# Decoder layer: convolution, window and sparse attention, gated merge, convolutional feed-forward

A Trainium2 kernel in raw Bass, and a series of changes to it. Each change is traced through the code, then its result is given.

The kernel runs one decoder layer over 1024 prompt tokens and 32 sample tokens as 152 numbered projection jobs, alternating between two halves of `RAW`, `WHI` and `WLO`. For each job the sync queue loads a weight tile into `RAW`, the scalar engine rounds it into `WHI`, the vector engine writes the remainder into `WLO`, and the tensor engine accumulates high and low products in PSUM `group(k)`. `raw_full`, `hi_ready`, `lo_ready`, `job_done` and `taken` count these stages, and `following` prepares the next job's weights while the current job is consumed. Around the jobs, the vector engine selects keys with `max` and `match_replace`, the gated branches are summed through `MACC` into `T3`, and `X2` carries the residual through `w_out` and three feed-forward groups. `Steps` orders dependent instructions on one engine by marking each one and waiting for the count.

## The inputs

The reference program's inputs, by name, type and shape:

~~~text
x_prompt: float32 [1, 1024, 1024]
x_sample: float32 [1, 32, 1024]
state_conv_a: float32 [1, 1, 2, 512]
cache_swa_k: float32 [1, 1, 128, 2, 64]
cache_swa_v: float32 [1, 1, 128, 2, 64]
cache_dsa_k: float32 [1, 1, 128, 2, 64]
cache_dsa_v: float32 [1, 1, 128, 2, 64]
cache_idx_k: float32 [1, 1, 128, 64]
state_ffn_conv: float32 [1, 1, 2, 2816]
norm_mix: float32 [1, 1024]
w_in: float32 [1, 1024, 6468]
conv_a: float32 [1, 3, 512]
w_a_out: float32 [1, 512, 1024]
attn_sinks: float32 [1, 8]
w_swa_o: float32 [1, 512, 1024]
w_dsa_o: float32 [1, 512, 1024]
w_out: float32 [1, 1024, 1024]
norm_ffn: float32 [1, 1024]
w_gate: float32 [1, 1024, 2816]
w_up: float32 [1, 1024, 2816]
conv_ffn: float32 [1, 3, 2816]
w_down: float32 [1, 2816, 1024]
norm_final: float32 [1024]
~~~

## The kernel

This version passes the check below. Parts that the changes do not touch are left out, as marked.

~~~python
from contextlib import ExitStack, contextmanager
import concourse.bass as bass
from concourse import mybir
ALU = mybir.AluOpType
ACT = mybir.ActivationFunctionType
AX = mybir.AxisListType
F32 = mybir.dt.float32
F32R = mybir.dt.float32r
P = 128
D = 1024
KT = D // P
SEQ, DEC = 1024, 32
TOK = SEQ + DEC
BANK = 512
NB = 3
PIECE = TOK // NB
NT = SEQ // P
D_CONV = 512
CT = D_CONV // P
HD = 64
NH, NKV = 8, 2
NJ = NH // NKV
PAST = 128
CHUNK = 64
TOPK, TOPK_S = 256, (PAST + DEC) // 4
IDXH = 4
D_FF = 2816
FT = D_FF // P
FFN_GROUPS = (8, 8, 6)
EPS = 1e-6
NEG = -1e30
TAKEN = -3.0e38
SCALE = HD ** -0.5
C_AB, C_AC, C_AX = 0, 512, 1024
C_QB, C_KB, C_VB = 1536, 2048, 2176
C_QC, C_KC, C_VC = 2304, 2816, 2944
C_QI, C_KI, C_WI = 3072, 3328, 3392
C_G = 3396
J_IDX = 0
J_A = J_IDX + 4
J_GA = J_A + 3 * CT
J_B = J_GA + 2 * KT
J_GB = J_B + NJ + 2
J_C = J_GB + 2 * KT
J_GC = J_C + NJ + 2
J_WO = J_GC + 2 * KT
J_FFN = []
J_DOWN = []
_n = J_WO + KT
for _g in FFN_GROUPS:
    J_FFN.append(_n)
    J_DOWN.append(_n + 2 * _g)
    _n += 2 * _g + KT
J_END = _n
V_NORM, V_CA, V_CF = 0, KT, KT + 3 * CT
V_ROWS = V_CF + 3 * FT
S_CA, S_CF = 0, 2 * CT
S_ROWS = S_CF + 2 * FT
N_CA, N_CF = 0, 4 * CT
N_COLS = N_CF + 4 * FT
SEL = [i for i in range(NT) if (i + 1) * P > TOPK]
SEL_AT = {}
_at = 0
for _i in SEL:
    SEL_AT[_i] = _at
    _at += (_i + 1) * P
SEL_COLS = _at
def rows_of(i):
    return P if i < NT else DEC
def apart(eng):
    eng.nop(nofuse=True)
class Steps:
    def __init__(self, eng, sem):
        self.eng, self.sem, self.n, self.marked = eng, sem, 0, 0
    def mark(self, instruction):
        instruction.then_inc(self.sem, 1)
        self.n, self.marked = self.n + 1, self.marked + 1
        return instruction
    def wait(self):
        self.eng.wait_ge(self.sem, self.n)
    @contextmanager
    def loop(self, i, count, per):
        start, marked = self.n, self.marked
        self.n = i * per + start
        yield
        assert self.marked - marked == per, (self.marked - marked, per)
        self.n = start + count * per
def build(nc, ins, outs):
    with ExitStack() as ctx:
        def sem(name):
            return ctx.enter_context(nc.semaphore(name))
        base = (nc.sbuf_base + 63) // 64 * 64
        UNIT = 4 * TOK
        def place(name, shape, dt, units, extra=0):
            return nc.alloc_sbuf_tensor_at(name, shape, dt, offset=base + int(units * UNIT) + extra)
        H_HI = place("h_hi", [P, KT, TOK], F32R, 0)
        X2 = place("residual", [P, KT, TOK], F32, 0)
        H_LO = place("h_lo", [P, KT, TOK], F32R, 8)
        G_HI = place("h2_hi", [P, KT, TOK], F32R, 8)
        Y = place("y", [P, 3, D], F32, 8)
        NF = place("norm_final_rows", [P, D], F32, 8, 3 * 4 * D)
        YJ = place("y_squares", [P, D], F32, 8, 4 * 4 * D)
        MACC = place("merge_sum", [P, KT, TOK], F32, 16)
        M_HI = place("merged_hi", [P, KT, TOK], F32R, 16)
        F_HI = place("ffn_hi", [P, KT, TOK], F32R, 16)
        XIN = place("x_rows", [P, 3, D], F32, 16)
        HN = place("h_rows", [P, 2, D], F32, 16, 3 * 4 * D)
        NG = place("norm_mix_rows", [P, D], F32, 16, 5 * 4 * D)
        XJ = place("x_squares", [P, D], F32, 16, 6 * 4 * D)
        A_HI = place("a_hi", [P, CT, TOK], F32R, 24)
        A_LO = place("a_lo", [P, CT, TOK], F32R, 28)
        QI = place("idx_q", [P, 2, TOK], F32, 24)
        KI = place("idx_k", [P, TOK], F32, 26)
        WIT = place("idx_w", [IDXH, TOK], F32, 27)
        QKV = place("q_k_v", [P, NJ + 2, TOK], F32, 24)
        O_HI = place("attn_hi", [P, NJ, TOK], F32R, 24)
        O_LO = place("attn_lo", [P, NJ, TOK], F32R, 30)
        G_LO = place("h2_lo", [P, KT, TOK], F32R, 24)
        MASK = place("key_mask", [P, SEL_COLS], F32, 34)
        V = place("v_rows", [P, NT + 1, P], F32, 38)
        S_SB = place("scores", [P, 2, D], F32, 38, 4608)
        PT = place("probs_t", [P, 4, BANK], F32, 38, 4608 + 8192)
        KI_ROWS = place("idx_k_rows", [P, NT + 1, HD], F32, 38, 4608 + 8192)
        M_LO = place("merged_lo", [P, KT, TOK], F32R, 34)
        F_LO = place("ffn_lo", [P, KT, TOK], F32R, 34)
        V_IN = place("vector_rows", [P, P], F32, 34)
        S_IN = place("state_rows", [P, P], F32, 34, 512)
        T0 = place("t0", [P, TOK + 4], F32, 42)
        T1 = place("t1", [P, TOK + 4], F32, 42, 4256)
        U = place("conv_in", [P, TOK + 4], F32, 42, 2 * 4256)
        T3 = place("t3", [P, TOK + 4], F32, 42, 3 * 4256)
        K_ROWS = place("k_rows", [P, NT + 1, P], F32, 42, 4096)
        KS = place("sample_k", [P, PAST + DEC], F32, 42, 8704)
        KC = place("cache_k_rows", [P, P], F32, 42, 8704 + 640)
        VC = place("cache_v_rows", [P, P], F32, 42, 8704 + 1152)
        QS = place("sample_q", [P, 2, P], F32, 42, 8704 + 1664)
        OSB = place("attn_rows", [P, BANK], F32, 42, 8704 + 2688)
        WS = place("sample_idx_w", [IDXH, P], F32, 42, 8704 + 2688)
        wbase = 42 * UNIT + 4 * 4256
        RAW = place("w_raw", [P, 2, KT, P], F32, 0, wbase)
        WHI = place("w_hi", [P, 2, KT, P], F32R, 0, wbase + 8192)
        WLO = place("w_lo", [P, 2, KT, P], F32R, 0, wbase + 16384)
        top = wbase + 24576
        fixed = {}
        def keep(name, cols, rows=P):
            nonlocal top
            fixed[name] = place(name, [rows, cols], F32, 0, top)
            top += (4 * cols + 31) // 32 * 32
            return fixed[name]
        IDENT = keep("ident", P)
        ONES = keep("ones", 1)
        VEC = keep("vectors", V_ROWS + S_ROWS)
        NEW = keep("new_states", N_COLS)
        MASK0 = keep("mask_causal", 2 * P)
        MASKW = keep("mask_window", 2 * P)
        MASK_S = keep("mask_sample", PAST + DEC)
        WI = keep("idx_w_rows", IDXH * (NT + 1))
        SINK = keep("sinks", NH)
        SINK_S = keep("sinks_sample", NKV)
        TOP8 = keep("top8", 8)
        STAT = keep("softmax_stats", 2 * 6 * NH)
        SS = keep("norm_stats", 4 * 12)
# ... lines 163 to 165 left out
        def vec(row):
            return VEC[:, row:row + 1]
        def vec_at(i, row):
            return VEC[:, bass.ds(i + row, 1)]
        PS = ctx.enter_context(nc.psum_tensor("ps", [P, 8, BANK], F32))
        raw_full = [sem("raw_full0"), sem("raw_full1")]
        hi_ready, lo_ready = sem("hi_ready"), sem("lo_ready")
        job_done = sem("job_done")
        taken = [sem("taken0"), sem("taken1")]
        x_in = [sem(f"x_in{k}") for k in range(3)]
        misc_in, x_sq, x_var, x_pow, x_rstd, h_rows, h_t, h_hi, h_lo = (
            sem(n) for n in ("misc_in", "x_sq", "x_var", "x_pow", "x_rstd", "h_rows", "h_t", "h_hi", "h_lo"))
        const_ready, tables_t, tables_ready = sem("const_ready"), sem("tables_t"), sem("tables_ready")
        pool_step, vector_step = sem("pool_step"), sem("vector_step")
        rows_t, rows_out = sem("rows_t"), sem("rows_out")
        side_in = [sem("side_in_idx"), sem("side_in_b"), sem("side_in_c")]
        stored = [sem("stored_idx"), sem("stored_b"), sem("stored_c")]
        staged = sem("staged")
        idx_s, idx_relu, idx_sum = sem("idx_s"), sem("idx_relu"), sem("idx_sum")
        a_sum, a_hi, a_lo = sem("a_sum"), sem("a_hi"), sem("a_lo")
        sum_ready, m_hi, m_lo = sem("sum_ready"), sem("m_hi"), sem("m_lo")
        s_done, masked, negated, exp_done = sem("s_done"), sem("masked"), sem("negated"), sem("exp_done")
        pt_done, pt_act, pt_dve, pv_done = sem("pt_done"), sem("pt_act"), sem("pt_dve"), sem("pv_done")
        sink_shift, sink_exp, o_rows, o_t = sem("sink_shift"), sem("sink_exp"), sem("o_rows"), sem("o_t")
        o_hi, o_lo = sem("o_hi"), sem("o_lo")
        xr_in = [sem("xr_in0"), sem("xr_in1")]
        xr_t, xr_out = sem("xr_t"), sem("xr_out")
        g_hi, g_lo, res_sq, ssq_sum = sem("g_hi"), sem("g_lo"), sem("res_sq"), sem("ssq_sum")
        ss_done, ss_var, ss_pow, ss_rstd, rb_done, rb_ready = (
            sem(n) for n in ("ss_done", "ss_var", "ss_pow", "ss_rstd", "rb_done", "rb_ready"))
        conv_out, silu_done, silu_scaled, f_hi, f_lo = (
            sem(n) for n in ("conv_out", "silu_done", "silu_scaled", "f_hi", "f_lo"))
        y_t, y_sq, y_var, y_pow, y_rstd, y_ready = (
            sem(n) for n in ("y_t", "y_sq", "y_var", "y_pow", "y_rstd", "y_ready"))
        nf_in = sem("nf_in")
        state_t, state_out = sem("state_t"), sem("state_out")
        y_out = [sem(f"y_out{k}") for k in range(3)]
        states_out = sem("states_out")
        w_in = ins["w_in"][0].rearrange("(k p) n -> p k n", p=P)
        w_a = ins["w_a_out"][0].rearrange("(k p) n -> p k n", p=P)
        w_b = ins["w_swa_o"][0].rearrange("(g j d) n -> g d j n", g=NKV, d=HD)
        w_c = ins["w_dsa_o"][0].rearrange("(g j d) n -> g d j n", g=NKV, d=HD)
        w_o = ins["w_out"][0].rearrange("(k p) n -> p k n", p=P)
        w_g = ins["w_gate"][0].rearrange("(k p) n -> p k n", p=P)
        w_u = ins["w_up"][0].rearrange("(k p) n -> p k n", p=P)
        w_d = ins["w_down"][0].rearrange("(k p) n -> p k n", p=P)
        def x_rows(i):
            return ins["x_prompt"][0, i * P:(i + 1) * P, :] if i < NT else ins["x_sample"][0]
        def group(k, rows=P):
            return PS[0:rows, NB * k:NB * k + NB, 0:PIECE]
        def tokens(ap):
            return ap.rearrange("p (b n) -> p b n", b=NB)
        def tile_at(buf, j):
            return buf[:, bass.ds(j, 1), :].rearrange("p a (b n) -> p (a b) n", b=NB)
# ... lines 220 to 248 left out
        def walk(kind, c0, q0, u0):
            c, q = c0, q0
            for u, unit in enumerate(units(kind)):
                for col in range(len(unit["heads"])):
                    yield dict(c=c, col=col, unit=unit, u=u0 + u, q=q, last=col + 1 == len(unit["heads"]))
                    c += 1
                    q += len(unit["chunks"])
        WINDOW = list(walk("window", 0, 0, 0))
        SPARSE = list(walk("sparse", len(WINDOW), WINDOW[-1]["q"] + len(WINDOW[-1]["unit"]["chunks"]),
                           NT + 1))
        for h, former in zip((WINDOW + SPARSE)[2:], WINDOW + SPARSE):
            h["q_before"] = former["q"] + len(former["unit"]["chunks"])
        def pt_wait(eng, q):
            eng.wait_ge(pt_dve if q % 2 else pt_act, q // 2 + 1)
        R_IDX_C, R_IDX_W, R_IDX_K = 0, 1, 2
        R_B_C, R_B_V, R_B_K = 5, 6, 9
        R_C_C, R_C_V, R_C_K = 10, 11, 14
        TRIPLES = [(0, 4), (4, 8), (8, 9)]
        block = ctx.enter_context(nc.Block())
        @block.sync
        def _(sp):
            for i in range(NT + 1):
                if i >= 3:
                    sp.wait_ge(h_rows, i - 2)
                    sp.wait_ge(x_sq, i - 2)
                sp.dma_start(XIN[0:rows_of(i), i % 3, :], x_rows(i)).then_inc(x_in[i % 3], 16)
                if i == 1:
                    sp.dma_start(RAW[:, 0, 0:4, :], w_in[:, 0:4, C_QI:C_QI + P]).then_inc(raw_full[0], 16)
                    sp.dma_start(RAW[:, 0, 4:8, :], w_in[:, 4:8, C_QI:C_QI + P]).then_inc(raw_full[0], 16)
            def free(n0, i, k):
                sp.wait_ge(lo_ready, n0 + 2 * i + k - 1)
                apart(sp)
            def load(k, dst_src):
                for dst, src in dst_src:
                    sp.dma_start(dst, src).then_inc(raw_full[k], 16)
            def plain(k, src, tiles=KT):
                half = tiles // 2
                return [(RAW[:, k, 0:half, :], src[:, 0:half]), (RAW[:, k, half:tiles, :], src[:, half:tiles])]
            def columns(w, at, width=P):
                return w[:, :, at:at + width]
            load(1, plain(1, columns(w_in, C_QI + P)))
            free(J_IDX, 1, 0)
            load(0, [(RAW[:, 0, :, a * HD:(a + 1) * HD], columns(w_in, C_KI, HD)) for a in range(2)])
            free(J_IDX, 1, 1)
            load(1, [(RAW[:, 1, 0:4, 0:IDXH], w_in[:, 0:4, C_WI:C_WI + IDXH]),
                     (RAW[:, 1, 4:8, 0:IDXH], w_in[:, 4:8, C_WI:C_WI + IDXH])])
            with sp.Fori(0, CT // 2) as i:
                for m in range(6):
                    t, at = m // 3, (C_AB, C_AC, C_AX)[m % 3]
                    free(J_A + 2 * (m // 2), 3 * i, m % 2)
                    load(m % 2, plain(m % 2, w_in[:, :, bass.ds(i * (2 * P) + (at + t * P), P)]))
            def gate_loads(n0, gate, split):
                with sp.Fori(0, KT) as j:
                    free(n0, j, 0)
                    load(0, plain(0, w_in[:, :, bass.ds(j * P + (C_G + gate * D), P)]))
                    free(n0, j, 1)
                    load(1, split(j))
            def head_rows(w):
                return lambda j: [(RAW[HD * g:HD * (g + 1), 1, 0:NJ, :], w[g, :, :, bass.ds(j * P, P)])
                                  for g in range(NKV)]
            def attention_loads(n0, q, kv):
                with sp.Fori(0, NJ // 2) as i:
                    for k in range(2):
                        free(n0, i, k)
                        load(k, [(RAW[:, k, :, g * HD:(g + 1) * HD],
                                  w_in[:, :, bass.ds(i * (2 * HD) + (q + k * HD + g * NJ * HD), HD)])
                                 for g in range(NKV)])
                for k in range(2):
                    free(n0, NJ // 2, k)
                    load(k, plain(k, columns(w_in, kv[k])))
            gate_loads(J_GA, 0, lambda j: plain(1, w_a[:, :, bass.ds(j * P, P)], CT))
            attention_loads(J_B, C_QB, (C_KB, C_VB))
            gate_loads(J_GB, 1, head_rows(w_b))
            attention_loads(J_C, C_QC, (C_KC, C_VC))
            gate_loads(J_GC, 2, head_rows(w_c))
            free(J_WO, 0, 0)
            load(0, plain(0, columns(w_o, 0)))
            sp.wait_ge(m_lo, KT)
            for i in range(NT + 1):
                if i >= 2:
                    sp.wait_ge(xr_t, i - 1)
                buf = (T1, T3)[i % 2]
                sp.dma_start(buf[0:rows_of(i), 0:D], x_rows(i)).then_inc(xr_in[i % 2], 16)
            free(J_WO, 0, 1)
            load(1, plain(1, columns(w_o, P)))
            with sp.Fori(1, KT // 2) as i:
                for k in range(2):
                    free(J_WO, i, k)
                    load(k, plain(k, w_o[:, :, bass.ds(i * (2 * P) + k * P, P)]))
            f0 = 0
            for g, nf in enumerate(FFN_GROUPS):
                with sp.Fori(0, nf) as f:
                    free(J_FFN[g], f, 0)
                    load(0, plain(0, w_g[:, :, bass.ds(f * P + f0 * P, P)]))
                    free(J_FFN[g], f, 1)
                    load(1, plain(1, w_u[:, :, bass.ds(f * P + f0 * P, P)]))
                with sp.Fori(0, KT // 2) as i:
                    for k in range(2):
                        free(J_DOWN[g], i, k)
                        load(k, plain(k, w_d[:, f0:f0 + nf, bass.ds(i * (2 * P) + k * P, P)], nf))
                f0 += nf
            sp.wait_ge(job_done, J_DOWN[-1])
            sp.dma_start(NF[:, :], ins["norm_final"].rearrange("(a n) -> a n", a=1).broadcast_to([P, D])).then_inc(nf_in, 16)
            for i in range(NT + 1):
                sp.wait_ge(y_ready, i + 1)
                out = outs[0][0, i * P:(i + 1) * P, :] if i < NT else outs[1][0]
                sp.dma_start(out, Y[0:rows_of(i), i % 3, :]).then_inc(y_out[i % 3], 16)
            for k in range(3):
                sp.wait_ge(y_out[k], 16 * len(range(k, NT + 1, 3)))
        @block.gpsimd
        def _(pool):
            step = Steps(pool, pool_step)
            def load(dst, src, s):
                pool.dma_start(dst, src).then_inc(s, 16)
            load(NG[:, :], ins["norm_mix"].broadcast_to([P, D]), misc_in)
# ... lines 364 to 372 left out
            nc.gpsimd.affine_select(out=IDENT[:, :], in_=IDENT[:, :], compare_op=ALU.not_equal, fill=1.0,
                                    base=0, pattern=[[-1, P]], channel_multiplier=1).then_inc(const_ready, 1)
            nc.gpsimd.memset(ONES[:, :], 1.0).then_inc(const_ready, 1)
            for a in range(2):
                load(KC[:, a * HD:(a + 1) * HD], ins["cache_idx_k"][0, 0], side_in[0])
            def power(src, dst, ready, done, n):
                pool.wait_ge(ready, n)
                nc.gpsimd.tensor_tensor(dst, src[0], src[1], ALU.pow).then_inc(done, 1)
            def half(rows):
                return ss[0:rows, 3, 0:1]
# ... lines 383 to 389 left out
            def kv(d):
                return d.rearrange("t g d -> t (g d)")
            pool.wait_ge(job_done, J_B)
            load(KC[:, :], kv(ins["cache_swa_k"][0, 0]), side_in[1])
            load(VC[:, :], kv(ins["cache_swa_v"][0, 0]), side_in[1])
# ... lines 395 to 398 left out
            for new, o_p, o_s in ((K_ROWS, 3, 10), (V, 4, 11)):
                pool.dma_start(kv(outs[o_p][0, 0]), new[:, NT - 1, :]).then_inc(stored[1], 16)
                pool.dma_start(kv(outs[o_s][0, 0])[P - DEC:P, :], new[0:DEC, NT, :]).then_inc(stored[1], 16)
            pool.wait_ge(job_done, J_GB + 2)
            pool.wait_ge(stored[1], 16 * 6)
            load(KC[:, :], kv(ins["cache_dsa_k"][0, 0]), side_in[2])
# ... lines 405 to 415 left out
            for g, nf in enumerate(FFN_GROUPS):
                with pool.Fori(0, nf) as f:
                    pool.wait_ge(silu_done, f + (at + 1))
                    nc.gpsimd.tensor_tensor(T0[:, 0:TOK], T0[:, 0:TOK], T3[:, 0:TOK],
                                            ALU.mult).then_inc(silu_scaled, 1)
                at += nf
            for i in range(NT + 1):
# ... lines 423 to 435 left out
        def _(pe):
            def project(n0, i, k, hi, lo, tiles=KT, rows=P):
                pe.wait_ge(lo_ready, n0 + 2 * i + k + 1)
                if not (isinstance(i, int) and n0 + 2 * i == 0):
                    pe.wait_ge(taken[k], n0 // 2 + i)
                for t in range(tiles):
                    for w, x in ((WHI, hi), (WHI, lo), (WLO, hi)):
                        for b in range(NB):
                            last = nc.tensor.matmul(
# ... lines 445 to 447 left out
                                stop=t == tiles - 1 and w is WLO)
                last.then_inc(job_done, 1)
            def transpose(out, in_, s=None):
                r = in_.shape[0]
                p0 = in_.start_partition()
                last = nc.tensor.transpose(out, in_, IDENT[p0:p0 + r, p0:p0 + r])
                if s is not None:
                    last.then_inc(s, 1)
# ... lines 456 to 510 left out
            def gates(n0, hi, lo, tiles):
                with pe.Fori(0, KT) as j:
                    project(n0, j, 0, H_HI, H_LO)
                    project(n0, j, 1, hi, lo, tiles=tiles)
            gates(J_GA, A_HI, A_LO, CT)
            def row_groups(n0, side, r_c, r_v, k_tiles):
                pe.wait_ge(side_in[side], 32)
                pe.wait_ge(rows_out, r_c)
                transpose(PS[:, 6 + r_c % 2, 0:P], KC[:, :], rows_t)
                for k in range(2):
                    pe.wait_ge(taken[k], n0 // 2 + 3)
                r = r_v
                for src, triples in ((NJ + 1, TRIPLES), (NJ, k_tiles)):
                    for a, b in triples:
                        pe.wait_ge(rows_out, r - 1)
                        for i in range(a, b):
                            n = rows_of(i)
                            transpose(PS[0:n, 6 + r % 2, (i - a) * P:(i - a + 1) * P],
                                      QKV[:, src, i * P:i * P + n], rows_t if i == b - 1 else None)
                        r += 1
                pe.wait_ge(rows_out, r)
# ... lines 532 to 569 left out
            def ot(h):
                u = h["u"]
                pe.wait_ge(o_rows, u + 1)
                if u > 0:
                    pe.wait_ge(o_lo, u)
                count = 1 if h["unit"]["sample"] else NJ
                for j in range(count):
                    transpose(PS[:, 7, j * P:(j + 1) * P], OSB[:, j * P:(j + 1) * P],
                              o_t if j == count - 1 else None)
# ... lines 579 to 606 left out
            for k in range(2):
                pe.wait_ge(taken[k], J_WO // 2)
            for i in range(NT + 1):
                r = rows_of(i)
# ... lines 611 to 623 left out
            for g, nf in enumerate(FFN_GROUPS):
                first = 0
                if g == 0:
                    first = 1
                    project(J_FFN[0], 0, 0, G_HI, G_LO)
                    pe.wait_ge(ssq_sum, KT + 1)
                    for i in range(11):
                        last = nc.tensor.matmul(PS[0:96, 6, i:i + 1], T0[:, i * 96:(i + 1) * 96],
# ... lines 632 to 644 left out
                with pe.Fori(first, nf) as f:
                    project(J_FFN[g], f, 0, G_HI, G_LO)
                    project(J_FFN[g], f, 1, G_HI, G_LO)
                pe.wait_ge(f_lo, sum(FFN_GROUPS[:g + 1]))
                with pe.Fori(0, KT // 2) as i:
                    for k in range(2):
                        project(J_DOWN[g], i, k, F_HI, F_LO, tiles=nf)
# ... lines 652 to 655 left out
            for i in range(NT + 1):
                r = rows_of(i)
                if i >= 3:
                    pe.wait_ge(y_ready, i - 2)
                for j in range(KT):
                    transpose(PS[0:r, 2 * (i % 3) + j // 4, (j % 4) * P:(j % 4 + 1) * P],
                              X2[:, j, i * P:i * P + r], y_t if j == KT - 1 else None)
        @block.scalar
        def _(act):
            def copy(out, in_):
                return nc.scalar.activation(out, in_, ACT.Copy)
            def split(n0, i, k):
                act.wait_ge(raw_full[k], 32 * (n0 // 2 + i + 1))
                if not (isinstance(i, int) and n0 + 2 * i == 0):
                    act.wait_ge(job_done, n0 + 2 * i + k - 1)
                copy(WHI[:, k, :, :], RAW[:, k, :, :]).then_inc(hi_ready, 1)
            def following(n0, i, k):
                split(n0, i, 1) if k == 0 else split(n0, i + 1, 0)
            def done(n0, i, k):
                act.wait_ge(job_done, n0 + 2 * i + k + 1)
            for i in range(NT + 1):
                r = rows_of(i)
# ... lines 678 to 727 left out
            with act.Fori(0, CT // 2) as i:
                for m in range(6):
                    n0, k, t = J_A + 2 * (m // 2), m % 2, m // 3
                    following(n0, 3 * i, k)
                    done(n0, 3 * i, k)
                    if m % 3 == 0:
                        act.wait_ge(a_lo, 2 * i + t + 1)
                        copy(tokens(T0[:, 0:TOK]), group(k)).then_inc(taken[k], 1)
                    elif m % 3 == 1:
                        copy(tokens(T1[:, 0:TOK]), group(k)).then_inc(taken[k], 1)
                    else:
                        act.wait_ge(a_sum, 2 * i + t + 1)
                        apart(act)
                        copy(tile_at(A_HI, 2 * i + t), tokens(T1[:, 0:TOK])).then_inc(a_hi, 1)
            def gates(n0, merged=False):
                with act.Fori(0, KT) as j:
                    following(n0, j, 0)
                    done(n0, j, 0)
                    act.wait_ge(taken[1], n0 // 2 + j)
                    nc.scalar.activation(tokens(T0[:, 0:TOK]), group(0), ACT.Sigmoid).then_inc(taken[0], 1)
                    following(n0, j, 1)
                    if merged:
                        act.wait_ge(sum_ready, j + 1)
                        apart(act)
                        copy(tile_at(M_HI, j), tokens(T3[:, 0:TOK])).then_inc(m_hi, 1)
            gates(J_GA)
            def attention_jobs(n0):
                with act.Fori(0, NJ // 2 + 1) as i:
                    for k in range(2):
                        following(n0, i, k)
                        done(n0, i, k)
                        apart(act)
                        copy(tile_at(QKV, 2 * i + k), group(k)).then_inc(taken[k], 1)
            def row_groups(side, r_c, r_v, k_tiles):
                act.wait_ge(rows_t, r_c + 1)
                copy(KS[:, 0:PAST], PS[:, 6 + r_c % 2, 0:PAST]).then_inc(rows_out, 1)
                r = r_v
                for dst, triples in ((V, TRIPLES), (K_ROWS, k_tiles)):
                    for a, b in triples:
                        act.wait_ge(rows_t, r + 1)
                        if b - a == 2:
                            copy(dst[:, a, :], PS[:, 6 + r % 2, 0:P])
                            copy(dst[0:DEC, a + 1, :], PS[0:DEC, 6 + r % 2, P:2 * P]).then_inc(rows_out, 1)
                        else:
                            n = rows_of(a)
                            copy(dst[0:n, a:b, :],
                                 PS[0:n, 6 + r % 2, 0:(b - a) * P].rearrange("p (t d) -> p t d", d=P)
                                 ).then_inc(rows_out, 1)
                        r += 1
# ... lines 777 to 787 left out
            def pt_out(h):
                unit, q = h["unit"], h["q"]
                for chunk in unit["chunks"]:
                    if q % 2 == 0:
                        rows = unit["values"][chunk[0]][1]
                        act.wait_ge(pt_done, q + 1)
                        copy(PT[0:rows, q % 4, 0:len(chunk) * P],
                             PS[0:rows, 4, 0:len(chunk) * P]).then_inc(pt_act, 1)
                    q += 1
# ... lines 797 to 818 left out
            act.wait_ge(stored[2], 16 * 4)
            gates(J_GC, merged=True)
            for i in range(NT + 1):
                r = rows_of(i)
                act.wait_ge(xr_t, i + 1)
                copy(X2[:, :, i * P:i * P + r],
                     PS[:, 2 * (i % 3):2 * (i % 3) + 2, :].rearrange("p b (j t) -> p (b j) t", t=P)[:, :, 0:r]
                     ).then_inc(xr_out, 1)
            with act.Fori(0, KT // 2) as i:
                for k in range(2):
                    j = 2 * i + k
                    following(J_WO, i, k)
                    act.wait_ge(taken[k], J_WO // 2 + i + 1)
                    apart(act)
                    nc.scalar.activation(tile_at(G_HI, j), tile_at(X2, j), ACT.Copy,
                                         scale=vec_at(j, V_NORM)).then_inc(g_hi, 1)
                    act.wait_ge(ssq_sum, j + 1)
                    apart(act)
                    nc.scalar.activation(tokens(T1[:, 0:TOK]), tile_at(X2, j), ACT.Square).then_inc(res_sq, 1)
            def ffn(g, f, f0):
                following(J_FFN[g], f, 0)
                act.wait_ge(conv_out, f + (f0 + 1))
                nc.scalar.activation(T0[:, 0:SEQ], T1[:, 0:SEQ], ACT.Silu)
                nc.scalar.activation(T0[:, SEQ:TOK], T1[:, SEQ + 2:TOK + 2], ACT.Silu).then_inc(silu_done, 1)
                following(J_FFN[g], f, 1)
                act.wait_ge(taken[1], J_FFN[g] // 2 + f + 1)
                apart(act)
                copy(tile_at(F_HI, f), tokens(T0[:, 0:TOK])).then_inc(f_hi, 1)
            f0 = 0
            for g, nf in enumerate(FFN_GROUPS):
                if g == 0:
                    ffn(0, 0, 0)
                with act.Fori(1 if g == 0 else 0, nf) as f:
                    ffn(g, f, f0)
                last_group = g == len(FFN_GROUPS) - 1
                count = KT // 2
                with act.Fori(0, count - 1 if last_group else count) as i:
                    following(J_DOWN[g], i, 0)
                    following(J_DOWN[g], i, 1)
                if last_group:
                    following(J_DOWN[g], count - 1, 0)
                f0 += nf
            act.wait_ge(state_t, 1)
            copy(U[0:N_COLS, 0:P], PS[0:N_COLS, 6, 0:P]).then_inc(state_out, 1)
# ... lines 863 to 871 left out
        def _(dve):
            step = Steps(dve, vector_step)
            V_ = nc.vector
            def split(n0, i, k):
                dve.wait_ge(hi_ready, n0 + 2 * i + k + 1)
                V_.tensor_tensor(WLO[:, k, :, :], RAW[:, k, :, :], WHI[:, k, :, :].bitcast(F32),
                                 ALU.subtract).then_inc(lo_ready, 1)
            def following(n0, i, k):
                split(n0, i, 1) if k == 0 else split(n0, i + 1, 0)
            def done(n0, i, k):
                dve.wait_ge(job_done, n0 + 2 * i + k + 1)
            def rsqrt(rows, var, power, power_done, n):
                dve.wait_ge(power_done, n)
# ... lines 885 to 904 left out
            def h_low(i):
                r = rows_of(i)
                dve.wait_ge(h_hi, i + 1)
                src = PS[:, 2 * (i % 3):2 * (i % 3) + 2, :].rearrange("p b (j t) -> p (b j) t", t=P)[:, :, 0:r]
                V_.tensor_tensor(H_LO[:, :, i * P:i * P + r], src,
                                 H_HI[:, :, i * P:i * P + r].bitcast(F32), ALU.subtract).then_inc(h_lo, 1)
# ... lines 911 to 938 left out
            def score(i):
                return MASK[:, SEL_AT[i]:SEL_AT[i] + (i + 1) * P] if i < NT else MASK_S[:, :]
# ... lines 941 to 953 left out
                                                ALU.add).then_inc(idx_sum, 1)
                    c += 1
                if i < NT:
                    dve.wait_ge(idx_sum, c)
                    step.mark(V_.memset(s[0:CHUNK, n - CHUNK:n], NEG))
            step.wait()
            def select(i, rounds):
                s = score(i)
                for _ in range(rounds):
                    apart(dve)
                    step.mark(V_.max(TOP8[:, :], s))
                    step.wait()
                    apart(dve)
                    step.mark(V_.match_replace(s, TOP8[:, :], s, TAKEN))
                    step.wait()
            def to_mask(i):
                step.mark(V_.tensor_scalar(score(i), score(i), TAKEN, NEG, ALU.not_equal, ALU.mult))
                step.wait()
            def conv_input(k, other):
                full = 2 * PIECE
                V_.tensor_tensor(U[:, 2:2 + full].rearrange("p (b n) -> p b n", b=2),
                                 PS[:, NB * k:NB * k + 2, 0:PIECE],
                                 other[:, 0:full].rearrange("p (b n) -> p b n", b=2), ALU.mult)
                V_.tensor_tensor(U[:, 2 + full:2 + SEQ], PS[:, NB * k + 2, 0:SEQ - full],
                                 other[:, full:SEQ], ALU.mult)
                V_.tensor_tensor(U[:, SEQ + 4:TOK + 4], PS[:, NB * k + 2, SEQ - full:PIECE],
                                 other[:, SEQ:TOK], ALU.mult).then_inc(taken[k], 1)
            def states(t, width, at_state, at_new):
                old = VEC[:, V_ROWS + at_state:V_ROWS + at_state + 2 * width].rearrange("p (s t) -> p s t", s=2)
                new = NEW[:, at_new:at_new + 4 * width].rearrange("p (s t) -> p s t", s=4)
                V_.tensor_copy(new[:, 0:2, bass.ds(t, 1)], U[:, SEQ:SEQ + 2].unsqueeze(2))
                V_.tensor_copy(new[:, 2:4, bass.ds(t, 1)], U[:, TOK + 2:TOK + 4].unsqueeze(2))
                step.mark(V_.tensor_copy(U[:, SEQ + 2:SEQ + 4].unsqueeze(2), old[:, :, bass.ds(t, 1)]))
                step.wait()
            def convolve(taps, out):
                n = TOK + 2
                step.mark(V_.tensor_scalar(out[:, 0:n], U[:, 0:n], taps[0], None, ALU.mult))
                for w in (1, 2):
                    step.wait()
                    last = V_.scalar_tensor_tensor(out[:, 0:n], U[:, w:n + w], taps[w], out[:, 0:n],
                                                   ALU.mult, ALU.add)
                    if w == 1:
                        step.mark(last)
                return last
            V_.memset(U[:, 0:2], 0.0).then_inc(a_lo, 1)
            dve.wait_ge(tables_ready, 1)
            ROUNDS = TOPK // 8
            with dve.Fori(0, CT // 2) as i:
                with step.loop(i, CT // 2, 2 * (1 + 3) + 2 * 2 * (ROUNDS // 2)):
                    for m in range(6):
# ... lines 1004 to 1017 left out
                        V_.tensor_tensor(T1[:, SEQ:TOK], T3[:, SEQ + 2:TOK + 2], T0[:, SEQ:TOK],
                                         ALU.mult).then_inc(a_sum, 1)
                        dve.wait_ge(a_hi, 2 * i + t + 1)
                        V_.tensor_tensor(tile_at(A_LO, 2 * i + t), tokens(T1[:, 0:TOK]),
                                         tile_at(A_HI, 2 * i + t).bitcast(F32),
                                         ALU.subtract).then_inc(a_lo, 1)
            def gates(n0, mode, i, rounds, per):
                with dve.Fori(0, KT) as j:
                    with step.loop(j, KT, per):
                        following(n0, j, 0)
                        select(i, rounds)
                        following(n0, j, 1)
                        done(n0, j, 1)
                        dve.wait_ge(taken[0], n0 // 2 + j + 1)
                        gate = tokens(T0[:, 0:TOK])
                        acc = tile_at(MACC, j)
                        if mode == "first":
                            V_.tensor_tensor(acc, group(1), gate, ALU.mult).then_inc(taken[1], 1)
                        else:
                            V_.tensor_tensor(tokens(T1[:, 0:TOK]), group(1), gate, ALU.mult).then_inc(taken[1], 1)
                            dve.wait_ge(taken[1], n0 // 2 + j + 1)
                            out = acc if mode == "middle" else tokens(T3[:, 0:TOK])
                            last = V_.tensor_tensor(out, acc, tokens(T1[:, 0:TOK]), ALU.add)
                            if mode == "last":
                                last.then_inc(sum_ready, 1)
                                dve.wait_ge(m_hi, j + 1)
                                V_.tensor_tensor(tile_at(M_LO, j), tokens(T3[:, 0:TOK]),
                                                 tile_at(M_HI, j).bitcast(F32),
                                                 ALU.subtract).then_inc(m_lo, 1)
            def attention_jobs(n0, i):
                rounds = (ROUNDS - 2) // 3
                with dve.Fori(0, NJ // 2 + 1) as x:
                    with step.loop(x, NJ // 2 + 1, 2 * rounds):
                        following(n0, x, 0)
                        select(i, rounds // 2)
                        following(n0, x, 1)
                        select(i, rounds - rounds // 2)
                select(i, ROUNDS - 3 * rounds)
                to_mask(i)
            def stage(n0, r_c):
                for k in range(2):
                    dve.wait_ge(taken[k], n0 // 2 + 3)
                V_.tensor_copy(QS[:, 0, :].rearrange("p (j t) -> p j t", t=DEC),
                               QKV[:, 0:NJ, SEQ:TOK]).then_inc(staged, 1)
                dve.wait_ge(rows_out, r_c + 1)
                V_.tensor_copy(KS[:, PAST:PAST + DEC], QKV[:, NJ, SEQ:TOK]).then_inc(staged, 1)
# ... lines 1064 to 1099 left out
            def pt_out(h):
                unit, q = h["unit"], h["q"]
                for chunk in unit["chunks"]:
                    if q % 2 == 1:
                        rows = unit["values"][chunk[0]][1]
                        dve.wait_ge(pt_done, q + 1)
                        V_.tensor_copy(PT[0:rows, q % 4, 0:len(chunk) * P],
                                       PS[0:rows, 5, 0:len(chunk) * P]).then_inc(pt_dve, 1)
                    q += 1
# ... lines 1109 to 1157 left out
            dve.wait_ge(xr_out, NT + 1)
            V_.memset(T0[:, 0:TOK], 0.0).then_inc(ssq_sum, 1)
            V_.memset(U[:, 0:2], 0.0)
            with dve.Fori(0, KT // 2) as i:
                for k in range(2):
# ... lines 1163 to 1165 left out
                    V_.tensor_tensor(tile_at(X2, j), group(k), tile_at(X2, j), ALU.add).then_inc(taken[k], 1)
                    dve.wait_ge(taken[k], J_WO // 2 + i + 1)
                    dve.wait_ge(g_hi, j + 1)
                    V_.scalar_tensor_tensor(tile_at(G_LO, j), tile_at(X2, j), vec_at(j, V_NORM),
                                            tile_at(G_HI, j).bitcast(F32), ALU.mult,
                                            ALU.subtract).then_inc(g_lo, 1)
                    dve.wait_ge(res_sq, j + 1)
                    dve.wait_ge(ssq_sum, j + 1)
                    V_.tensor_tensor(T0[:, 0:TOK], T0[:, 0:TOK], T1[:, 0:TOK], ALU.add).then_inc(ssq_sum, 1)
            def second_norm():
                dve.wait_ge(ss_done, 1)
# ... lines 1177 to 1185 left out
            def ffn(g, f, f0):
                following(J_FFN[g], f, 0)
                if g == 0 and isinstance(f, int):
                    second_norm()
                done(J_FFN[g], f, 0)
                conv_input(0, T3)
                dve.wait_ge(taken[0], J_FFN[g] // 2 + f + 1)
                states(f + f0, FT, S_CF, N_CF)
                convolve([vec_at(f, V_CF + w * FT + f0) for w in range(3)], T1).then_inc(conv_out, 1)
                following(J_FFN[g], f, 1)
                done(J_FFN[g], f, 1)
                dve.wait_ge(silu_scaled, f + (f0 + 1))
                V_.tensor_tensor(tokens(T0[:, 0:TOK]), group(1), tokens(T0[:, 0:TOK]),
                                 ALU.mult).then_inc(taken[1], 1)
                dve.wait_ge(f_hi, f + (f0 + 1))
                V_.tensor_tensor(tile_at(F_LO, f), tokens(T0[:, 0:TOK]), tile_at(F_HI, f).bitcast(F32),
                                 ALU.subtract).then_inc(f_lo, 1)
            def down(g, i, k, more=True):
                if more:
                    following(J_DOWN[g], i, k)
                done(J_DOWN[g], i, k)
                j = 2 * i + k
                V_.tensor_tensor(tile_at(X2, j), group(k), tile_at(X2, j), ALU.add).then_inc(taken[k], 1)
            f0 = 0
            for g, nf in enumerate(FFN_GROUPS):
                if g == 0:
                    ffn(0, 0, 0)
                with dve.Fori(1 if g == 0 else 0, nf) as f:
                    if g == 0:
                        with step.loop(f - 1, nf - 1, 3):
                            ffn(g, f, f0)
                    else:
                        with step.loop(f, nf, 3):
                            ffn(g, f, f0)
                last_group = g == len(FFN_GROUPS) - 1
                with dve.Fori(0, KT // 2 - 1 if last_group else KT // 2) as i:
# ... lines 1222 to 1241 left out
_INS = ["x_prompt", "x_sample", "state_conv_a", "cache_swa_k", "cache_swa_v", "cache_dsa_k", "cache_dsa_v",
        "cache_idx_k", "state_ffn_conv", "norm_mix", "w_in", "conv_a", "w_a_out", "attn_sinks", "w_swa_o",
        "w_dsa_o", "w_out", "norm_ffn", "w_gate", "w_up", "conv_ffn", "w_down", "norm_final"]
_OUTS = [(1, SEQ, D), (1, DEC, D),
# ... lines 1246 to 1249 left out
def kernel(**inputs):
# ... lines 1251 to 1256 left out
    for name in _INS:
        a = _np.ascontiguousarray(inputs[name])
        arrays[f"in_{name}"] = a
        ins[name] = nc.dram_tensor(f"in_{name}", a.shape, _mybir.dt.from_np(a.dtype), kind="ExternalInput").ap()
    outs = [nc.dram_tensor(f"out_{i}", shape, _mybir.dt.float32, kind="ExternalOutput").ap()
# ... lines 1262 to 1266 left out
~~~

## The check

Each version is built for the chip and then run in the instruction-level simulator with its race detector on. The run must end, and the outputs must be finite and agree with the reference within bounds. A version can fail by a data race (a PSUM bank conflict among them), a semaphore race, a deadlock, NaN or inf, wrong values, a read of memory that it has not written, or a refusal by the build. The simulator fills memory that was never written with NaN and refuses most reads of bytes that still belong to an earlier tile.

## Change 1, to the kernel above

~~~diff
--- before.py
+++ after.py
@@ -67,8 +67,8 @@
 SEL_COLS = _at
 def rows_of(i):
     return P if i < NT else DEC
-def apart(eng):
-    eng.nop(nofuse=True)
+def apart(eng, sem):
+    eng.wait_ge(sem, 1)
 class Steps:
     def __init__(self, eng, sem):
         self.eng, self.sem, self.n, self.marked = eng, sem, 0, 0
@@ -176,7 +176,7 @@
         misc_in, x_sq, x_var, x_pow, x_rstd, h_rows, h_t, h_hi, h_lo = (
             sem(n) for n in ("misc_in", "x_sq", "x_var", "x_pow", "x_rstd", "h_rows", "h_t", "h_hi", "h_lo"))
         const_ready, tables_t, tables_ready = sem("const_ready"), sem("tables_t"), sem("tables_ready")
-        pool_step, vector_step = sem("pool_step"), sem("vector_step")
+        pool_step, vector_step, scalar_step = sem("pool_step"), sem("vector_step"), sem("scalar_step")
         rows_t, rows_out = sem("rows_t"), sem("rows_out")
         side_in = [sem("side_in_idx"), sem("side_in_b"), sem("side_in_c")]
         stored = [sem("stored_idx"), sem("stored_b"), sem("stored_c")]
@@ -193,8 +193,8 @@
         g_hi, g_lo, res_sq, ssq_sum = sem("g_hi"), sem("g_lo"), sem("res_sq"), sem("ssq_sum")
         ss_done, ss_var, ss_pow, ss_rstd, rb_done, rb_ready = (
             sem(n) for n in ("ss_done", "ss_var", "ss_pow", "ss_rstd", "rb_done", "rb_ready"))
-        conv_out, silu_done, silu_scaled, f_hi, f_lo = (
-            sem(n) for n in ("conv_out", "silu_done", "silu_scaled", "f_hi", "f_lo"))
+        conv_out, silu_done, silu_scaled, ffn_sum, f_hi, f_lo = (
+            sem(n) for n in ("conv_out", "silu_done", "silu_scaled", "ffn_sum", "f_hi", "f_lo"))
         y_t, y_sq, y_var, y_pow, y_rstd, y_ready = (
             sem(n) for n in ("y_t", "y_sq", "y_var", "y_pow", "y_rstd", "y_ready"))
         nf_in = sem("nf_in")
@@ -277,7 +277,7 @@
                     sp.dma_start(RAW[:, 0, 4:8, :], w_in[:, 4:8, C_QI:C_QI + P]).then_inc(raw_full[0], 16)
             def free(n0, i, k):
                 sp.wait_ge(lo_ready, n0 + 2 * i + k - 1)
-                apart(sp)
+                apart(sp, lo_ready)
             def load(k, dst_src):
                 for dst, src in dst_src:
                     sp.dma_start(dst, src).then_inc(raw_full[k], 16)
@@ -662,6 +662,7 @@
                               X2[:, j, i * P:i * P + r], y_t if j == KT - 1 else None)
         @block.scalar
         def _(act):
+            step = Steps(act, scalar_step)
             def copy(out, in_):
                 return nc.scalar.activation(out, in_, ACT.Copy)
             def split(n0, i, k):
@@ -737,7 +738,7 @@
                         copy(tokens(T1[:, 0:TOK]), group(k)).then_inc(taken[k], 1)
                     else:
                         act.wait_ge(a_sum, 2 * i + t + 1)
-                        apart(act)
+                        apart(act, a_sum)
                         copy(tile_at(A_HI, 2 * i + t), tokens(T1[:, 0:TOK])).then_inc(a_hi, 1)
             def gates(n0, merged=False):
                 with act.Fori(0, KT) as j:
@@ -748,7 +749,6 @@
                     following(n0, j, 1)
                     if merged:
                         act.wait_ge(sum_ready, j + 1)
-                        apart(act)
                         copy(tile_at(M_HI, j), tokens(T3[:, 0:TOK])).then_inc(m_hi, 1)
             gates(J_GA)
             def attention_jobs(n0):
@@ -756,7 +756,6 @@
                     for k in range(2):
                         following(n0, i, k)
                         done(n0, i, k)
-                        apart(act)
                         copy(tile_at(QKV, 2 * i + k), group(k)).then_inc(taken[k], 1)
             def row_groups(side, r_c, r_v, k_tiles):
                 act.wait_ge(rows_t, r_c + 1)
@@ -829,11 +828,11 @@
                     j = 2 * i + k
                     following(J_WO, i, k)
                     act.wait_ge(taken[k], J_WO // 2 + i + 1)
-                    apart(act)
+                    apart(act, taken[k])
                     nc.scalar.activation(tile_at(G_HI, j), tile_at(X2, j), ACT.Copy,
                                          scale=vec_at(j, V_NORM)).then_inc(g_hi, 1)
                     act.wait_ge(ssq_sum, j + 1)
-                    apart(act)
+                    apart(act, ssq_sum)
                     nc.scalar.activation(tokens(T1[:, 0:TOK]), tile_at(X2, j), ACT.Square).then_inc(res_sq, 1)
             def ffn(g, f, f0):
                 following(J_FFN[g], f, 0)
@@ -841,8 +840,8 @@
                 nc.scalar.activation(T0[:, 0:SEQ], T1[:, 0:SEQ], ACT.Silu)
                 nc.scalar.activation(T0[:, SEQ:TOK], T1[:, SEQ + 2:TOK + 2], ACT.Silu).then_inc(silu_done, 1)
                 following(J_FFN[g], f, 1)
-                act.wait_ge(taken[1], J_FFN[g] // 2 + f + 1)
-                apart(act)
+                act.wait_ge(ffn_sum, f + (f0 + 1))
+                apart(act, ffn_sum)
                 copy(tile_at(F_HI, f), tokens(T0[:, 0:TOK])).then_inc(f_hi, 1)
             f0 = 0
             for g, nf in enumerate(FFN_GROUPS):
@@ -960,10 +959,10 @@
             def select(i, rounds):
                 s = score(i)
                 for _ in range(rounds):
-                    apart(dve)
+                    apart(dve, vector_step)
                     step.mark(V_.max(TOP8[:, :], s))
                     step.wait()
-                    apart(dve)
+                    apart(dve, vector_step)
                     step.mark(V_.match_replace(s, TOP8[:, :], s, TAKEN))
                     step.wait()
             def to_mask(i):
@@ -1197,6 +1196,8 @@
                 dve.wait_ge(silu_scaled, f + (f0 + 1))
                 V_.tensor_tensor(tokens(T0[:, 0:TOK]), group(1), tokens(T0[:, 0:TOK]),
                                  ALU.mult).then_inc(taken[1], 1)
+                dve.wait_ge(taken[1], J_FFN[g] // 2 + f + 1)
+                V_.tensor_copy(TOP8[:, 0:1], ONES[:, 0:1]).then_inc(ffn_sum, 1)
                 dve.wait_ge(f_hi, f + (f0 + 1))
                 V_.tensor_tensor(tile_at(F_LO, f), tokens(T0[:, 0:TOK]), tile_at(F_HI, f).bitcast(F32),
                                  ALU.subtract).then_inc(f_lo, 1)
~~~

The change turns `apart` from a nop into a second wait on a named semaphore, drops it before the `M_HI` and `QKV` copies, and gates the `F_HI` copy on a new `ffn_sum`. Two things are to be checked: whether the `M_HI` and `QKV` copies build and stay behind `sum_ready` and `job_done` without a separator, and whether `ffn_sum` reaching its count implies the product in `T0` is complete.

`act.wait_ge(sum_ready, j + 1)` and `done(n0, i, k)` now stand directly in front of the copies into `tile_at(M_HI, j)` and `tile_at(QKV, 2 * i + k)`. The vector engine's `dve.wait_ge(a_hi, 2 * i + t + 1)` already stands so before the write to `tile_at(A_LO, 2 * i + t)`; both expressions become register operations. Each add into `T3` raises `sum_ready` once, so `j + 1` covers trip `j`. Each `project` raises `job_done` on its last matmul, and matmuls complete in program order (the Trainium skill, "TensorE: Matmul & The Clock Gate"). Both copies build and stay ordered.

The product in `T0` raises `taken[1]`. `J_FFN` is 84, 108 and 132, so its count is 42, 54 or 66 plus `f + 1`. The vector engine waits for exactly that count before the copy into `TOP8` that raises `ffn_sum`, once per tile. With `f0` at 0, 8 and 16, `f + (f0 + 1)` therefore implies a finished product.

Each `apart` left on `sp` and `act` asks for 1 behind a wait of at least 1 on the same semaphore, as in `free(J_IDX, 1, 0)`. On the vector engine the `step.wait()` behind the marked memsets of the scores stands before the first `select`, so `vector_step` has reached 1 there.

Verdict: it passes the check.

Result: the version passed the check.

## Change 2, to the kernel above

~~~diff
--- before.py
+++ after.py
@@ -176,7 +176,7 @@
         misc_in, x_sq, x_var, x_pow, x_rstd, h_rows, h_t, h_hi, h_lo = (
             sem(n) for n in ("misc_in", "x_sq", "x_var", "x_pow", "x_rstd", "h_rows", "h_t", "h_hi", "h_lo"))
         const_ready, tables_t, tables_ready = sem("const_ready"), sem("tables_t"), sem("tables_ready")
-        pool_step, vector_step = sem("pool_step"), sem("vector_step")
+        pool_step, vector_step, scalar_step = sem("pool_step"), sem("vector_step"), sem("scalar_step")
         rows_t, rows_out = sem("rows_t"), sem("rows_out")
         side_in = [sem("side_in_idx"), sem("side_in_b"), sem("side_in_c")]
         stored = [sem("stored_idx"), sem("stored_b"), sem("stored_c")]
@@ -193,8 +193,8 @@
         g_hi, g_lo, res_sq, ssq_sum = sem("g_hi"), sem("g_lo"), sem("res_sq"), sem("ssq_sum")
         ss_done, ss_var, ss_pow, ss_rstd, rb_done, rb_ready = (
             sem(n) for n in ("ss_done", "ss_var", "ss_pow", "ss_rstd", "rb_done", "rb_ready"))
-        conv_out, silu_done, silu_scaled, f_hi, f_lo = (
-            sem(n) for n in ("conv_out", "silu_done", "silu_scaled", "f_hi", "f_lo"))
+        conv_out, silu_done, silu_scaled, ffn_sum, f_hi, f_lo = (
+            sem(n) for n in ("conv_out", "silu_done", "silu_scaled", "ffn_sum", "f_hi", "f_lo"))
         y_t, y_sq, y_var, y_pow, y_rstd, y_ready = (
             sem(n) for n in ("y_t", "y_sq", "y_var", "y_pow", "y_rstd", "y_ready"))
         nf_in = sem("nf_in")
@@ -829,11 +829,9 @@
                     j = 2 * i + k
                     following(J_WO, i, k)
                     act.wait_ge(taken[k], J_WO // 2 + i + 1)
-                    apart(act)
                     nc.scalar.activation(tile_at(G_HI, j), tile_at(X2, j), ACT.Copy,
                                          scale=vec_at(j, V_NORM)).then_inc(g_hi, 1)
                     act.wait_ge(ssq_sum, j + 1)
-                    apart(act)
                     nc.scalar.activation(tokens(T1[:, 0:TOK]), tile_at(X2, j), ACT.Square).then_inc(res_sq, 1)
             def ffn(g, f, f0):
                 following(J_FFN[g], f, 0)
@@ -841,8 +839,7 @@
                 nc.scalar.activation(T0[:, 0:SEQ], T1[:, 0:SEQ], ACT.Silu)
                 nc.scalar.activation(T0[:, SEQ:TOK], T1[:, SEQ + 2:TOK + 2], ACT.Silu).then_inc(silu_done, 1)
                 following(J_FFN[g], f, 1)
-                act.wait_ge(taken[1], J_FFN[g] // 2 + f + 1)
-                apart(act)
+                act.wait_ge(ffn_sum, f + (f0 + 1))
                 copy(tile_at(F_HI, f), tokens(T0[:, 0:TOK])).then_inc(f_hi, 1)
             f0 = 0
             for g, nf in enumerate(FFN_GROUPS):
@@ -960,10 +957,8 @@
             def select(i, rounds):
                 s = score(i)
                 for _ in range(rounds):
-                    apart(dve)
                     step.mark(V_.max(TOP8[:, :], s))
                     step.wait()
-                    apart(dve)
                     step.mark(V_.match_replace(s, TOP8[:, :], s, TAKEN))
                     step.wait()
             def to_mask(i):
@@ -1197,6 +1192,8 @@
                 dve.wait_ge(silu_scaled, f + (f0 + 1))
                 V_.tensor_tensor(tokens(T0[:, 0:TOK]), group(1), tokens(T0[:, 0:TOK]),
                                  ALU.mult).then_inc(taken[1], 1)
+                dve.wait_ge(taken[1], J_FFN[g] // 2 + f + 1)
+                V_.tensor_copy(TOP8[:, 0:1], ONES[:, 0:1]).then_inc(ffn_sum, 1)
                 dve.wait_ge(f_hi, f + (f0 + 1))
                 V_.tensor_tensor(tile_at(F_LO, f), tokens(T0[:, 0:TOK]), tile_at(F_HI, f).bitcast(F32),
                                  ALU.subtract).then_inc(f_lo, 1)
~~~

The change deletes `apart` before the `G_HI`, `T1` square and `F_HI` activations and inside `select`, and gates the `F_HI` copy on a new `ffn_sum`. Two things are to be checked: whether the instructions in `select` and the looped activations build with their waits directly in front of them, and whether `ffn_sum` reaching its count implies that the product in `T0` is complete.

In `select`, `max` and `match_replace` use the fixed `TOP8` and `score(i)`, and only the wait values come from the loop. `G_HI`, the square and `F_HI` add loop-indexed addresses. The vector engine's `dve.wait_ge(g_hi, j + 1)` already stands directly before a write to `tile_at(G_LO, j)` with `vec_at(j, V_NORM)`, so a loop-valued wait in front of a loop-addressed instruction lowers to register operations.

A nop only waits for earlier instructions to be dispatched (the Trainium skill, "PSUM — Partial Sum Buffer"), so it gave no completion order. `step.wait()` after each mark orders `max` and `match_replace`; `taken[k]` at `38 + i + 1` covers `X2`; `ssq_sum` at `j + 1`, one memset plus `j` adds, frees `T1`. These places hold.

The product in `T0` raises `taken[1]` to `J_FFN[g] // 2 + f + 1`, with bases 42, 54 and 66. The vector engine waits for that count before the `TOP8` copy raises `ffn_sum`, once for each of 22 tiles. `f + (f0 + 1)` therefore implies that this tile's product is complete before `F_HI` reads it.

Verdict: it passes the check.

Result: the version passed the check.

## Change 3, to the kernel above

~~~diff
--- before.py
+++ after.py
@@ -193,8 +193,8 @@
         g_hi, g_lo, res_sq, ssq_sum = sem("g_hi"), sem("g_lo"), sem("res_sq"), sem("ssq_sum")
         ss_done, ss_var, ss_pow, ss_rstd, rb_done, rb_ready = (
             sem(n) for n in ("ss_done", "ss_var", "ss_pow", "ss_rstd", "rb_done", "rb_ready"))
-        conv_out, silu_done, silu_scaled, f_hi, f_lo = (
-            sem(n) for n in ("conv_out", "silu_done", "silu_scaled", "f_hi", "f_lo"))
+        conv_out, silu_done, silu_scaled, ffn_sum, f_hi, f_lo = (
+            sem(n) for n in ("conv_out", "silu_done", "silu_scaled", "ffn_sum", "f_hi", "f_lo"))
         y_t, y_sq, y_var, y_pow, y_rstd, y_ready = (
             sem(n) for n in ("y_t", "y_sq", "y_var", "y_pow", "y_rstd", "y_ready"))
         nf_in = sem("nf_in")
@@ -277,7 +277,6 @@
                     sp.dma_start(RAW[:, 0, 4:8, :], w_in[:, 4:8, C_QI:C_QI + P]).then_inc(raw_full[0], 16)
             def free(n0, i, k):
                 sp.wait_ge(lo_ready, n0 + 2 * i + k - 1)
-                apart(sp)
             def load(k, dst_src):
                 for dst, src in dst_src:
                     sp.dma_start(dst, src).then_inc(raw_full[k], 16)
~~~

The change declares a semaphore `ffn_sum` that nothing uses and removes the nop between the `lo_ready` wait in `free` and the weight load that follows. Two things are to be checked: whether the looped loads, with wait values and source offsets taken from the loop index, build without the nop, and whether every DMA into `RAW` still starts only after `lo_ready` has reached its count.

In the loops `free` waits for `n0 + 2 * i + k - 1`, and `load` then issues two DMAs into a fixed half of `RAW` from a source whose offset comes from the index. The second DMA of each pair already builds with such an offset and no nop in front. A loop-valued wait directly before a loop-addressed instruction also builds already: `dve.wait_ge(g_hi, j + 1)` before the write to `tile_at(G_LO, j)`. Wait values and offsets alike become register operations, so the loads build.

DMA engines do not wait on semaphores; the issuing sequencer does so before dispatch (the Trainium skill, "DMA: Bandwidth & Descriptors"). Both DMAs of job n are thus issued only once `lo_ready` has reached n - 1, from 1 for job 2 to 150 for job 151.

The vector engine raises `lo_ready` once per job, in order, so n - 1 covers job n - 2, the last user of that half. Its `split` first waits for `hi_ready`, so the scalar engine's read of `RAW` is finished too. The half is free before it is overwritten.

Verdict: it passes the check.

Result: the version passed the check.

## Change 4, on top of change 1

This one passes the check and is taken as given; later changes start from it.

~~~diff
--- before.py
+++ after.py
@@ -749,6 +749,7 @@
                     following(n0, j, 1)
                     if merged:
                         act.wait_ge(sum_ready, j + 1)
+                        apart(act, sum_ready)
                         copy(tile_at(M_HI, j), tokens(T3[:, 0:TOK])).then_inc(m_hi, 1)
             gates(J_GA)
             def attention_jobs(n0):
@@ -756,6 +757,7 @@
                     for k in range(2):
                         following(n0, i, k)
                         done(n0, i, k)
+                        apart(act, job_done)
                         copy(tile_at(QKV, 2 * i + k), group(k)).then_inc(taken[k], 1)
             def row_groups(side, r_c, r_v, k_tiles):
                 act.wait_ge(rows_t, r_c + 1)
~~~

## Change 5, on top of change 4

~~~diff
--- before.py
+++ after.py
@@ -843,7 +843,6 @@
                 nc.scalar.activation(T0[:, SEQ:TOK], T1[:, SEQ + 2:TOK + 2], ACT.Silu).then_inc(silu_done, 1)
                 following(J_FFN[g], f, 1)
                 act.wait_ge(ffn_sum, f + (f0 + 1))
-                apart(act, ffn_sum)
                 copy(tile_at(F_HI, f), tokens(T0[:, 0:TOK])).then_inc(f_hi, 1)
             f0 = 0
             for g, nf in enumerate(FFN_GROUPS):
@@ -961,10 +960,8 @@
             def select(i, rounds):
                 s = score(i)
                 for _ in range(rounds):
-                    apart(dve, vector_step)
                     step.mark(V_.max(TOP8[:, :], s))
                     step.wait()
-                    apart(dve, vector_step)
                     step.mark(V_.match_replace(s, TOP8[:, :], s, TAKEN))
                     step.wait()
             def to_mask(i):
~~~

The change removes the second wait, made by `apart`, before the `F_HI` copy and before both instructions in each round of `select`. Two things are to be checked: whether the `F_HI` copy, whose wait value and address both come from the loop index, builds and stays behind `ffn_sum`, and whether `vector_step` still orders each `max` and `match_replace` through `TOP8` and the score buffer.

`act.wait_ge(ffn_sum, f + (f0 + 1))` now stands directly before the copy into `tile_at(F_HI, f)`. The vector engine already has `dve.wait_ge(f_hi, f + (f0 + 1))` directly before the write to `tile_at(F_LO, f)`, with the same two expressions lowered to registers, so the form builds. The removed wait asked for 1, and `f + (f0 + 1)` runs from 1 to 22, so the remaining wait covers it. `ffn_sum` rises on the `TOP8` copy, which itself waits for `taken[1]` at `J_FFN[g] // 2 + f + 1`, the product's own increment. The copy stays behind the product in `T0`.

In `select`, `max` writes `TOP8` and is marked. `step.wait()` then holds the vector engine until `vector_step` counts it, before `match_replace` reads `TOP8` and rewrites the score buffer. A second mark and `step.wait()` close the round before the next `max` reads that buffer.

Inside `attention_jobs` each trip has 5 + 5 rounds, 20 marks, equal to `2 * rounds`, which `Steps.loop` asserts. Every count is exact without the wait for 1.

Verdict: it passes the check.

Result: the version passed the check.

## Change 6, on top of change 4

~~~diff
--- before.py
+++ after.py
@@ -321,17 +321,13 @@
             gate_loads(J_GB, 1, head_rows(w_b))
             attention_loads(J_C, C_QC, (C_KC, C_VC))
             gate_loads(J_GC, 2, head_rows(w_c))
-            free(J_WO, 0, 0)
-            load(0, plain(0, columns(w_o, 0)))
             sp.wait_ge(m_lo, KT)
             for i in range(NT + 1):
                 if i >= 2:
                     sp.wait_ge(xr_t, i - 1)
                 buf = (T1, T3)[i % 2]
                 sp.dma_start(buf[0:rows_of(i), 0:D], x_rows(i)).then_inc(xr_in[i % 2], 16)
-            free(J_WO, 0, 1)
-            load(1, plain(1, columns(w_o, P)))
-            with sp.Fori(1, KT // 2) as i:
+            with sp.Fori(0, KT // 2) as i:
                 for k in range(2):
                     free(J_WO, i, k)
                     load(k, plain(k, w_o[:, :, bass.ds(i * (2 * P) + k * P, P)]))
~~~

The change moves the sync queue's first `w_out` load from before the `m_lo` wait into the `J_WO` loop, which now starts at 0 and covers all eight tiles. Two things are to be checked: whether `m_lo` can reach `KT` before the scalar engine's `split` needs that load's `raw_full[0]` count, and whether the loop's `free` calls at index 0 wait for the right `lo_ready` counts.

`gates(J_GC, merged=True)` ends with trip `j` = 7, where the scalar engine's `following(n0, j, 1)` calls `split(n0, 8, 0)` for job 76. It waits for `raw_full[0]` at 32 * (30 + 8 + 1) = 1248. Before the sync queue stops at `sp.wait_ge(m_lo, KT)`, it has loaded the 38 even jobs 0 to 74, 32 counts each, which is 1216. Job 76 is now loaded only in the loop behind that wait.

The scalar engine therefore leaves `hi_ready` at 76. In the same trip the vector engine calls `split` for job 76 in its own `following(n0, j, 1)` and needs `hi_ready` at 77. The product, the sum into `T3` and the write to `tile_at(M_LO, j)` all come after it, so `m_lo` stays at 7. The sync queue needs 8, and each of the three engines waits for the next.

The `free` calls are right: `free(J_WO, 0, 0)` asks for `lo_ready` at 75 and `free(J_WO, 0, 1)` for 76, which cover jobs 74 and 75. The loop is never reached, so the kernel deadlocks.

Verdict: it deadlocks.

Result: the version deadlocked.

~~~text
DeadlockException: Deadlock detected!
simulate(): machine quiescent with 7 timeline(s) still parked — deadlock:
  Core 0: SP waits for DVE, DVE waits for ACT, ACT waits for SP.
  The program has branches, so an instruction said to be still to come may never run.
  Core 0: SP is stuck at I-445 (DMACopy, kernel.py:329): m_lo (Sem142) is 7 and must be >= 8. DVE I-9396 (TensorTensor, kernel.py:1041) adds 1 on each pass of its loop, and DVE is stuck in that loop at I-9381.
  Core 0: DVE is stuck at I-9381 (TensorTensor, kernel.py:874): hi_ready (Sem102) is 76 and must be >= 77. ACT I-6726 (Activation, kernel.py:663) adds 1 on each pass of its loop, and ACT is stuck in that loop at I-10201; 18 more instructions would add to it.
[cut]
~~~
